# A change to a kernel

A Trainium2 kernel in raw Bass. Each change is traced through the code before it is run; then its result is given, and at the end why.

## The inputs

From the reference program:

~~~python
D_MODEL = 1024
BATCH = 1
SEQ = 128
DEPTH = 2
DEC_BATCH = 1
DEC_SEQ = 1024
PAST_LEN = 128
GRID_W = 64
Q_BLOCK = 128
ROPE_BASE = 10000.0
EPS = 1e-6
N_MIXERS = 4
GROUP_W = D_MODEL // N_MIXERS
D_MIX = N_MIXERS * GROUP_W
MLA_HEADS = 4
MLA_NOPE = 64
MLA_ROPE = 32
MLA_V = GROUP_W // MLA_HEADS
MLA_Q_RANK = D_MODEL // 4
MLA_KV_RANK = D_MODEL // 8
GQA_HEADS = 4
GQA_KV_HEADS = 2
GQA_HD = GROUP_W // GQA_HEADS
DIFF_HEADS = 4
DIFF_VD = GROUP_W // DIFF_HEADS
DIFF_HD = DIFF_VD // 2
HY_W = GROUP_W
HY_ORDER = 2
HY_CONV = 3
HY_EMB = 33
HY_BANDS = (HY_EMB - 1) // 2
HY_FFN = 64
HY_DECAY_MIN = 3.07
HY_DECAY_MAX = 15.35
SPLIT_SIZES = (MLA_Q_RANK, MLA_KV_RANK, MLA_ROPE, GROUP_W,
               GQA_HEADS * GQA_HD, GQA_KV_HEADS * GQA_HD, GQA_KV_HEADS * GQA_HD, GROUP_W,
               DIFF_HEADS * 2 * DIFF_HD, DIFF_HEADS * 2 * DIFF_HD, DIFF_HEADS * DIFF_VD, GROUP_W,
               3 * HY_W, GROUP_W)
P_IN = sum(SPLIT_SIZES)
~~~

The reference program's inputs, by name, type and shape:

~~~text
x_prompt: float32 [1, 128, 1024]
x_sample: float32 [1, 1024, 1024]
cache_mla_ckv: float32 [1, 2, 128, 128]
cache_mla_krope: float32 [1, 2, 128, 32]
cache_gqa_k: float32 [1, 2, 128, 2, 64]
cache_gqa_v: float32 [1, 2, 128, 2, 64]
cache_diff_k: float32 [1, 2, 128, 4, 64]
cache_diff_v: float32 [1, 2, 128, 4, 64]
c: float32 [1, 1024]
c_ctx: float32 [1024]
norm_pre: float32 [2, 1024]
norm_post: float32 [2, 1024]
ada_w: float32 [2, 1024, 3072]
ada_b: float32 [2, 3072]
w_in: float32 [2, 1024, 3488]
w_out: float32 [2, 1024, 1024]
mla_q_norm: float32 [2, 256]
mla_wq_b: float32 [2, 256, 384]
mla_kv_norm: float32 [2, 128]
mla_wkv_b: float32 [2, 128, 512]
gqa_q_norm: float32 [2, 64]
gqa_k_norm: float32 [2, 64]
diff_lq1: float32 [2, 32]
diff_lk1: float32 [2, 32]
diff_lq2: float32 [2, 32]
diff_lk2: float32 [2, 32]
diff_subln: float32 [2, 64]
hy_conv_w: float32 [2, 3, 768]
hy_conv_b: float32 [2, 768]
hy_fw1: float32 [2, 33, 64]
hy_fb1: float32 [2, 64]
hy_fw2: float32 [2, 64, 64]
hy_fb2: float32 [2, 64]
hy_fw3: float32 [2, 64, 1024]
hy_freq: float32 [2, 2, 64]
hy_decay: float32 [2, 256]
hy_bias: float32 [2, 2, 256]
~~~

## The kernel

This version passes the check below. Parts that the changes do not touch are left out, as marked.

~~~python
import math
from contextlib import ExitStack
import concourse.bass as bass
import numpy as np
from concourse import mybir
F32 = mybir.dt.float32
F32R = mybir.dt.float32r
ACT = mybir.ActivationFunctionType
ALU = mybir.AluOpType
AX = mybir.AxisListType
P = 128
D = 1024
KD = D // P
DEPTH = 2
NT = 8
TT = NT + 1
TOK = TT * P
CACHE, PROMPT = NT, NT + 1
NKEY = NT + 2
GW = 256
MLA_HEADS = 4
EPS = 1e-6
WC = 512
# ... lines 24 to 32 left out
PARTS = ((0, 512), (512, 512), (1024, 128))
# ... lines 34 to 42 left out
OT = W0 + 2 * KD * WC
FREE = OT + KD * TOK
# ... lines 45 to 58 left out
XV = OT
A_CSIL = SGH + 2 * D
F_FEAT, F_ARG, F_K = TI, TI + TOK, TI + 2 * TOK
# ... lines 62 to 64 left out
QA = FREE
KA = QA + 4 * TOK
VV = KA + 4 * NKEY * P
KB = VV + NKEY * GW
PT = KB + 4 * NKEY * P
SLOTS = {"mla": PT, "gqa": KB, "diff0": KB, "diff1": KB}
PROB = {"mla": PT + 4 * 1152, "gqa": KB + 8 * 1152, "diff0": PT, "diff1": PT}
DD = PT + 6 * 1152
DQ, LAMQ, LAMP = DD + 512, DD + 1024, DD + 1152
OE = PT + 7 * 1152
ATT_END = OE + GW
QB_MLA = OT + 2 * TOK
TH = {"mla": GATE_T, "gqa": PT + 5504, "diff": KB + 4 * 1152}
ZB = PT
# ... lines 79 to 81 left out
QS = CT + 384
ROPE_MLA = QS + 768
# ... lines 84 to 94 stand in the diff
NARENA = max(ATT_END, HY_END + GW)
STAGES = ["input", "hyena", "mla", "gqa", "diff0", "diff1 and out"]
PAIRS = {"mla": ((0, 1), (2, 3)), "gqa": ((0, 1), (2, 3)), "diff0": ((0, 1),), "diff1": ((0, 1),)}
DK = {"mla": 96, "gqa": 64, "diff0": 32, "diff1": 32}
OUT_TILE = {"mla": 0, "gqa": 2, "diff0": 4, "diff1": 5, "hy": 6}
MAPS = {"mla": 1, "gqa": 1, "diff0": 2, "diff1": 2}
NSLOT = {"mla": 4, "gqa": 8, "diff0": 4, "diff1": 4}
QUERY_TILES = {1: [(0, 1), (2, 3), (4, 5), (6, 7), (NT,)], 2: [(t,) for t in range(TT)]}
BLOCKS = {g: [(tiles, p) for tiles in QUERY_TILES[MAPS[g]] for p in range(len(PAIRS[g]))] for g in PAIRS}
# ... lines 104 to 106 left out
UNITS = {g: [(n, i, ti) for n, (tiles, p) in enumerate(BLOCKS[g]) for i in range(2) for ti in range(len(tiles))]
         for g in PAIRS}
# ... lines 109 to 115 stand in the diff
    return min(u for u, x in enumerate(UNITS[grp]) if x[0] == n)
def key_tiles(grp, n):
    return (PROMPT,) if BLOCKS[grp][n][0] == (NT,) else tuple(range(TT))
def pieces(grp, u):
    return 1 if key_tiles(grp, UNITS[grp][u][0]) == (PROMPT,) else 3
def piece_number(grp, u, j):
    return sum(pieces(grp, x) for x in range(u)) + j
# ... lines 123 to 165 left out
    def up(self, name, key=None, n=1):
        s = self.raw(name)
        self.count[name] += n
        self.mark[name, key] = self.count[name]
        return s, n
    def now(self, name):
        return self.raw(name), self.count[name]
    def at(self, name, key=None):
        return self.raw(name), (self.known[1][name, key] if self.known else 1)
    def all(self, name):
        return self.raw(name), (self.known[0][name] if self.known else 1)
class Banks:
# ... lines 178 to 181 left out
    def next(self):
        self.turn += 1
        return [self.turn % 8]
# ... lines 185 to 192 left out
    def claim(self, job, banks, drains=1):
# ... lines 194 to 199 left out
        assert job not in self.jobs, job
# ... lines 201 to 208 left out
    def full(self, job):
        return self.s.raw(f"bank{self.bank(job)}_filled"), (self.known[2][job][1] if self.known else 1)
    def drained(self, job):
        return self.s.up(f"bank{self.bank(job)}_drained", job)
    def emptied(self, job):
        return self.s.raw(f"bank{self.bank(job)}_drained"), (self.known[2][job][2] if self.known else 1)
def program(nc, I, outs, known=None):
    with ExitStack() as ctx:
        ctx.enter_context(nc.allow_non_contiguous_dma(reason="a few short parameter columns"))
        S = Signals(nc, ctx, known)
        K = Banks(S, known)
# ... lines 220 to 222 left out
        R = nc.alloc_sbuf_tensor_at("arena", [P, NARENA], F32, offset=arena_offset)
# ... lines 224 to 231 left out
        def at(off, *shape, parts=P, base=0):
            v = R[base:base + parts, off:off + int(np.prod(shape))]
            if len(shape) == 1:
                return v
            g = "abcd"[:len(shape)]
            return v.rearrange(f"p ({' '.join(g)}) -> p {' '.join(g)}", **dict(zip(g, shape)))
# ... lines 238 to 254 left out
        def B(job, n=512, parts=P):
            return bank[K.bank(job)][0:parts, 0:n]
# ... lines 257 to 262 left out
        def stage_value(k):
            return S.raw("stage_done"), 4 * k
# ... lines 265 to 275 left out
        def _(sp):
            def load(dst, src, name, key=None):
                sp.dma_start(dst, src).then_inc(*S.up(name, key, 16))
            sp.dma_start(ident[:, :], I["ident"]).then_inc(S.raw("constants"), 16)
            sp.dma_start(sel[:, :, :], I["sel"]).then_inc(S.raw("constants"), 16)
            sp.dma_start(craw[:, :, 0:1], I["c"].rearrange("o (k p) -> p k o", p=P)).then_inc(S.raw("constants"), 16)
            sp.dma_start(craw[:, :, 1:2], I["c_ctx"].rearrange("(o k p) -> p k o", p=P, o=1)).then_inc(S.raw("constants"), 16)
            sp.dma_start(halves[:, :], I["halves"]).then_inc(S.raw("constants"), 16)
            sp.dma_start(negt[:, :], I["negt"]).then_inc(S.raw("constants"), 16)
            with sp.Fori(0, DEPTH) as l:
# ... lines 286 to 348 left out
                load(at(TI, 4096), I["tab_i"], "inverse_table")
                chunk()
                sp.wait_ge(*S.at("product_made", 0))
                sp.wait_ge(*S.at("product_prompt", 0))
# ... lines 353 to 359 stand in the diff
                load(at(KVGAIN, P), row("mla_kv_norm"), "mla_params")
                load(at(CKEY_MLA, P), I["cache_mla_ckv"][0][bass.ds(l, 1)].rearrange("o p n -> (o p) n"), "mla_params")
                load(at(CROPE, 32), I["cache_mla_krope"][0][bass.ds(l, 1)].rearrange("o p n -> (o p) n"), "mla_params")
                sp.wait_ge(*S.at("state_ready", "mla"))
                sp.dma_start(outs["new_mla_ckv"][0][bass.ds(l, 1)].rearrange("o p n -> (o p) n"),
                             at(CKVOUT, P)).then_inc(*S.up("state_stored", ("mla", 0), 16))
                sp.dma_start(outs["new_mla_krope"][0][bass.ds(l, 1)].rearrange("o p n -> (o p) n"),
# ... lines 367 to 380 stand in the diff
                             at(ZB + 256, P)).then_inc(*S.up("state_stored", ("gqa", 0), 16))
                sp.dma_start(outs["new_gqa_v"][0][bass.ds(l, 1)].rearrange("o p h n -> (o p) (h n)"),
# ... lines 383 to 400 stand in the diff
                                 .rearrange("o p h n -> (o p) (h n)"),
                                 at(ZB + P, P)).then_inc(*S.up("state_stored", f"diff{part}", 16))
                    if part == 0:
                        sp.wait_ge(*K.emptied(("v", "diff", NT)))
                        sp.dma_start(outs["new_diff_v"][0][bass.ds(l, 1)].rearrange("o p h n -> (o p) (h n)"),
                                     at(VV + PROMPT * GW, GW)).then_inc(*S.up("values_stored", None, 16))
                chunk()
                chunk()
                sp.wait_ge(*S.at("scores", ("diff1", 2 * len(UNITS["diff1"]) - 1)))
                load(at(GR, 2 * D), gates_kept, "gate_rows_back")
                def store_x(t):
                    sp.wait_ge(*S.at("x_updated", t))
                    sp.dma_start(xs[bass.ds(l + 1, 1)][:, rows(t), :].rearrange("o p n -> (o p) n"),
# ... lines 414 to 432 left out
        def _(pe):
# ... lines 434 to 444 left out
            with pe.Fori(0, DEPTH) as l:
                def weights(c, j=0):
                    pe.wait_ge(*S.at(f"weights{SLOT[c, j]}_loaded", (c, j)))
# ... lines 448 to 557 left out
                def project(grp, kind, t, c, c0, n, banks):
                    job = (kind, grp, t)
                    ps = claim(job, banks)
                    for k in range(KD):
                        last = mm(ps[:, 0:n], hT[:, k, t * P:(t + 1) * P], W[:, SLOT[c, 0], k, c0:c0 + n],
                                  k == 0, k == KD - 1)
                    last.then_inc(*K.done(job))
                def gate(grp, c, c0, f, i, banks):
                    weights(c)
                    tok, n = PARTS[i]
                    ps = claim(("gate", grp, f, i), banks)
                    for k in range(KD):
                        last = mm(ps[:, 0:n], W[:, SLOT[c, 0], k, c0 + f * P:c0 + (f + 1) * P],
                                  hT[:, k, tok:tok + n], k == 0, k == KD - 1)
                    last.then_inc(*K.done(("gate", grp, f, i)))
                def prompt_values():
                    weights("diff_vg")
                    ps = claim(("v", "diff", NT), K.next())
                    for k in range(KD):
                        last = mm(ps[:, 0:GW], hT[:, k, NT * P:TT * P], W[:, SLOT["diff_vg", 0], k, 0:GW],
                                  k == 0, k == KD - 1)
                    last.then_inc(*K.done(("v", "diff", NT)))
# ... lines 580 to 594 left out
                for o in range(2):
# ... lines 596 to 606 left out
                    if o == 1:
                        pe.wait_ge(*K.emptied(("Yp", 0)))
# ... lines 609 to 631 left out
                    ps = claim(("Yp", o), K.next())
                    for ri in range(2):
                        last = mm(ps[:, 0:GW], ti[:, 0, ri, :], at(B3 + 4096 + ri * GW, GW), ri == 0, ri == 1)
                    last.then_inc(*K.done(("Yp", o)))
                def out_tile(grp, t, src, banks):
                    pe.wait_ge(*K.emptied(("Y", 1, t // 2) if t < NT else ("Yp", 1)))
                    ps = claim(("oT", grp, t), banks)
                    for i in range(src.shape[1] // P):
# ... lines 640 to 647 stand in the diff
                stage_end(pe)
                def diff_project(grp, i, banks):
                    ps = claim(("proj", grp, i), banks)
                    for k in range(KD):
                        w = W[:, SLOT["diff", 0], k, :].rearrange("p (a b n) -> p a b n", a=2, b=2)
                        last = mm(ps[:, 0:256], hT[:, k, i * P:(i + 1) * P], w[:, :, int(grp[4]), :],
                                  k == 0, k == KD - 1)
                    last.then_inc(*K.done(("proj", grp, i)))
                def attention(grp):
                    units, steps = UNITS[grp], tail_step(grp)
                    turned_by = {}
                    for u in range(len(units)):
                        for j in range(pieces(grp, u)):
                            turned_by[piece_number(grp, u, j)] = f"turned_{piece_engine(grp, u, j)}"
# ... lines 662 to 666 left out
                    def scores(x, chunk):
# ... lines 668 to 673 left out
                        for j, (c, w) in enumerate(parts):
# ... lines 675 to 684 left out
                            if j == len(parts) - 1:
                                last.then_inc(*S.up("scores", (grp, x)))
                    def turn(u, j):
# ... lines 688 to 698 left out
                        last.then_inc(*S.up("turned", (grp, number)))
                    def values(n):
# ... lines 701 to 703 left out
                        for kt in kts:
                            if kt == kts[0]:
                                take_bank(7, S.at("read_out", (grp, n)))
                                for eng in ("scalar", "vector"):
                                    own = [(u, j) for u in range(u0, u1 + 1) for j in range(pieces(grp, u))
                                           if piece_engine(grp, u, j) == eng]
                                    if own:
                                        pe.wait_ge(*S.at(f"turned_{eng}", (grp, piece_number(grp, *own[-1]))))
# ... lines 712 to 758 left out
                def out_product(t, half):
                    if (t, half) == (0, 0):
                        for x in range(2):
                            pe.wait_ge(*S.at("exps", ("diff1", 2 * len(UNITS["diff1"]) - 2 + x)))
                    for b, (n0, _) in enumerate(HEADS_NORMED):
                        if t == n0 and half == 0:
                            pe.wait_ge(*S.at("normed", ("diff1", b)))
# ... lines 766 to 770 left out
                def diff_attention(grp):
# ... lines 772 to 777 left out
                    def scores(u, s):
# ... lines 779 to 785 left out
                        last.then_inc(*S.up("scores", (grp, x)))
                    def turn(u, j):
# ... lines 788 to 795 left out
                        last.then_inc(*S.up("turned", (grp, number)))
                    def values(n):
                        kts = key_tiles(grp, n)
                        take_bank(7, S.at("read_out", (grp, n)))
                        if n == 0:
                            pe.wait_ge(*K.emptied(("v", "diff", NT)))
                            pe.wait_ge(*K.emptied(("v", grp, 1)))
                        pe.wait_ge(*S.at("turned_scalar", (grp, piece_number(grp, 2 * n + 1, pieces(grp, 2 * n + 1) - 1))))
# ... lines 804 to 822 left out
                    for g in range(steps):
# ... lines 824 to 841 left out
                            values(n)
                        if grp == "diff0" and g == len(units):
# ... lines 844 to 852 stand in the diff
                    pe.wait_ge(*S.at("latent", t))
                    ps = claim(("cT", t), K.next())
# ... lines 855 to 860 left out
                def mla_expand(t):
                    pe.wait_ge(*K.emptied(("cT", t)))
                    if t < TT:
                        ps = claim(("q", t), K.next())
# ... lines 865 to 867 left out
                    ps = claim(("kv", t), K.next())
                    mm(ps[:, :], at(CT + 2 * P, P), at(WKVB, 512)).then_inc(*K.done(("kv", t)))
                def mla_turn(t):
                    if t < TT:
                        pe.wait_ge(*S.at("q_roped", t))
                        ps = claim(("qT", t), K.next())
# ... lines 874 to 878 left out
                    ps = claim(("kT", t), K.next())
                    for h in range(MLA_HEADS):
# ... lines 881 to 889 stand in the diff
                    if i == 1:
                        pe.wait_ge(*S.at("mla_params"))
# ... lines 892 to 895 left out
                K.restart(AHEAD["gqa"])
                attention("mla")
                stage_end(pe)
                def parts_turned(grp, t):
                    pe.wait_ge(*S.at("split", (grp, t)))
                    src = split_buf[:, (t % 2) * 896:(t % 2) * 896 + SPLIT_W[grp]].bitcast(F32)
                    rows = 128 if grp == "gqa" else 96
                    if t < TT:
                        ps = claim(("qT", grp, t), K.next())
                        for i in range(4):
                            last = flip(ps[0:rows, i * P:(i + 1) * P], src[:, i * rows:(i + 1) * rows])
                        last.then_inc(*K.done(("qT", grp, t)))
                    ps = claim(("kT", grp, t), K.next())
                    for i in range(4):
                        c, n = (512 + 192 * (i // 2) + 128 * (i % 2), 128 - 64 * (i % 2)) if grp == "gqa" else \
                            (384 + i * 96, 96)
# ... lines 912 to 939 stand in the diff
                    K.restart(AHEAD["diff0"])
# ... lines 941 to 944 left out
                    if grp != "diff1":
# ... lines 946 to 952 left out
        def _(act):
# ... lines 954 to 957 left out
            act.dma_start(xs[0], I["x"]).then_inc(S.raw("x_copied"), 16)
            nc.scalar.activation(csil[:, :, :], craw[:, :, :], ACT.Tanh, scale=0.5).then_inc(S.raw("silu_ready"), 1)
            with act.Fori(0, DEPTH) as l:
# ... lines 961 to 975 left out
                for o in (1, 0):
# ... lines 977 to 986 left out
                    for a0 in range(4):
                        for p in range(2):
                            job = ("FE", o, a0, p)
                            act.wait_ge(*K.full(job))
                            nc.scalar.mul(at(B2 + (a0 * 2 + p) * 512, 512), B(job), 1.0 / N_SAMPLE
                                          ).then_inc(*K.drained(job))
# ... lines 993 to 995 left out
                    nc.scalar.mul(at(B2 + 4096, 512), B(("FEp", o)), 1.0 / N_PROMPT).then_inc(*K.drained(("FEp", o)))
                act.wait_ge(*K.emptied(("modT",)))
                act.wait_ge(*K.emptied(("gate_row", 1, 1)))
                for t in range(TT):
# ... lines 1000 to 1005 left out
                    last.then_inc(*K.drained(job))
# ... lines 1007 to 1012 left out
                for f in range(6):
# ... lines 1014 to 1016 left out
                    for i in range(3):
# ... lines 1018 to 1020 left out
                        nc.scalar.copy(dst, B(job, 512 if i < 2 else P)).then_inc(*K.drained(job))
# ... lines 1022 to 1024 left out
                    nc.scalar.activation(at(CU + (f % 2) * TOK, D), at(u + P, D), ACT.Identity,
                                         scale=hcw[:, f, 1:2], bias=hcw[:, f, 3:4])
                    nc.scalar.activation(at(CU + (f % 2) * TOK + D, P), at(u + 10 * P + 1, P), ACT.Identity,
                                         scale=hcw[:, f, 1:2], bias=hcw[:, f, 3:4]).then_inc(*S.up("middle_tap", f))
# ... lines 1029 to 1035 left out
                def half_tanh(grp, t, c0=0):
# ... lines 1037 to 1042 left out
                def gate_tanh(grp, f, i, order):
                    job, n, turn = ("gate", grp, f, i), PARTS[i][1], order.index((f, i))
                    act.wait_ge(*K.full(job))
                    if turn >= 2:
                        act.wait_ge(*K.emptied(("gate", grp, *order[turn - 2])))
                    if turn >= 1 and grp == "diff":
                        act.wait_ge(*K.emptied(("gate", grp, *order[turn - 1])))
                    nc.scalar.activation(at(TH[grp] + (turn % 2 if grp != "diff" else 0) * 512, n), B(job, n), ACT.Tanh,
                                         scale=0.5).then_inc(*S.up("half_tanh", (grp, f, i)))
                six = [(f, i) for f in range(2) for i in range(3)]
# ... lines 1053 to 1083 left out
                def attention(grp):
                    units = UNITS[grp]
                    def exps(x):
# ... lines 1087 to 1090 left out
                        if x >= 3:
                            act.wait_ge(*S.at("turned", (grp, piece_number(grp, x - 3, pieces(grp, x - 3) - 1))))
# ... lines 1093 to 1098 left out
                    def take(u, j):
# ... lines 1100 to 1106 left out
                        act.wait_ge(*S.at("turned", (grp, number)))
# ... lines 1108 to 1130 left out
                def diff_attention(grp):
                    units = UNITS[grp]
                    def exps(u, m):
                        x, parts = 2 * u + m, chunks(BLOCKS[grp][units[u][0]][0][0])
                        nk, w = len(parts), parts[0][1]
                        if m == 0:
                            buf = PROB[grp] + (u % 4) * 1152
                            if u >= 4:
                                act.wait_ge(*S.at("turned", (grp, piece_number(grp, u - 4, pieces(grp, u - 4) - 1))))
# ... lines 1140 to 1149 left out
                    def take(u, j):
                        if not (0 <= u < len(units) and j < pieces(grp, u)):
                            return
                        n, number = units[u][0], piece_number(grp, u, j)
# ... lines 1154 to 1156 left out
                        act.wait_ge(*S.at("turned", (grp, number)))
                        nc.scalar.copy(at(SLOTS[grp] + slot(grp, u) * 1152 + 512 * j, nk * P), bank[b][:, 0:nk * P]
                                       ).then_inc(*S.up("turned_scalar", (grp, number)))
                    def head_roots(b):
                        nq = P * (HEADS_NORMED[b][1] - HEADS_NORMED[b][0])
                        act.wait_ge(*S.at("squares_summed", (grp, b)))
                        nc.scalar.activation(at(DQ, nq), bank[7][:, 0:nq], ACT.Ln, scale=1.0 / 64
# ... lines 1164 to 1173 stand in the diff
                        nc.scalar.copy(at(VV, NKEY, GW)[:, 4 * half:4 * half + 4, c:c + P],
                                       B(job).rearrange("p (a n) -> p a n", a=4)).then_inc(*K.drained(job))
                    nc.scalar.preload_act_table_set("natural_log_exp_and_others")
                    for g in range(tail_step(grp)):
# ... lines 1178 to 1188 left out
                            take(g - 3, 2)
                        if g < len(units):
# ... lines 1191 to 1199 stand in the diff
                    job = ("v", "diff", NT)
                    act.wait_ge(*K.full(job))
                    nc.scalar.copy(at(VV + PROMPT * GW, GW), B(job, GW)).then_inc(*K.drained(job))
                for i in range(TT + 3):
                    if i < TT:
                        job, z = ("proj", "mla", i), ZB + (i % 2) * WC
# ... lines 1206 to 1209 left out
                        nc.scalar.copy(at(z, 416), B(job, 416)).then_inc(*K.drained(job))
# ... lines 1211 to 1216 left out
                    if 2 <= i <= TT + 1:
                        job, t = ("qT", i - 2), i - 2
                        if t < TT:
# ... lines 1220 to 1222 left out
                            nc.scalar.mul(q_parts[0:96, :, t * P:(t + 1) * P],
                                          B(job, parts=96).rearrange("p (h n) -> p h n", h=MLA_HEADS),
                                          DK["mla"] ** -0.5).then_inc(*S.up("q_high", t))
                    if 1 <= i <= TT + 1:
                        t = i - 1
                        if t < TT:
# ... lines 1229 to 1232 left out
                            nc.scalar.copy(at(QS, 384), B(job, 384)).then_inc(*K.drained(job))
# ... lines 1234 to 1240 left out
                        nc.scalar.copy(at(QS + 384, MLA_HEADS, 96)[:, :, 0:64], kv[:, :, 0:64]).then_inc(*K.drained(job))
# ... lines 1242 to 1248 left out
                act.wait_ge(*S.at("state_stored", "mla"))
                attention("mla")
                stage_end(act)
                for grp in ("gqa", "diff0", "diff1"):
                    rows, pn = (128, 512) if grp == "gqa" else (96, 256)
                    def parts_turned(t):
                        if t < TT:
                            job = ("qT", grp, t)
                            act.wait_ge(*K.full(job))
                            nc.scalar.copy(q_parts[0:rows, :, t * P:(t + 1) * P],
                                           B(job, parts=rows).rearrange("p (a n) -> p a n", a=4)).then_inc(*K.drained(job))
                        job, kt = ("kT", grp, t), CACHE if t == TT else key_tile(t)
                        act.wait_ge(*K.full(job))
                        if grp == "gqa":
                            ps = B(job).rearrange("p (a b n) -> p a b n", a=2, b=2)
                            kp = k_parts[:, :, kt * P:(kt + 1) * P].rearrange("p (a b) n -> p a b n", a=2)
                            nc.scalar.copy(kp[:, :, 0, :], ps[:, :, 0, :])
                            nc.scalar.copy(kp[0:64, :, 1, :], ps[0:64, :, 1, :]).then_inc(*K.drained(job))
# ... lines 1267 to 1274 stand in the diff
                            act.wait_ge(*K.full(job))
                            if i >= 2:
                                act.wait_ge(*S.at("split", (grp, i - 2)))
                            nz = 384 if grp == "gqa" else 256
                            ins = nc.scalar.copy(at(z, nz), B(job)[:, 0:nz])
# ... lines 1280 to 1294 stand in the diff
                        nc.scalar.activation(lamv[:, 2:4], lamv[:, 0:2], ACT.Exp).then_inc(*S.up("lambda_exps"))
                    act.wait_ge(*S.at("state_stored", grp))
# ... lines 1297 to 1300 left out
                    if grp != "diff1":
# ... lines 1302 to 1308 left out
        def _(v):
# ... lines 1310 to 1325 left out
            with v.Fori(0, DEPTH) as l:
                mod = at(A_MOD, 3072)
                def add_ada_bias(j):
                    v.wait_ge(*S.at("ada_params"))
                    v.wait_ge(*K.full(("ada", j)))
                    tt(mod[:, j * 512:(j + 1) * 512], B(("ada", j)),
                       at(A_ADAB + j * 512, 512), ALU.add).then_inc(*K.drained(("ada", j)))
# ... lines 1333 to 1336 left out
                for n in (1, 2):
                    for i, (c, w) in enumerate(PARTS):
# ... lines 1339 to 1342 left out
                        nc.vector.tensor_scalar(at(F_ARG + c, w, parts=64), B(job, w, 64), fwp[:, n - 1:n],
                                                fwp[:, n + 1:n + 2], ALU.add, ALU.mult).then_inc(*K.drained(job))
# ... lines 1345 to 1357 left out
                def modulation():
# ... lines 1359 to 1361 left out
                    nc.vector.scalar_tensor_tensor(mcol[:, KD:2 * KD, :], mt[:, KD:2 * KD, :], 1.0,
                                                   gpre[:, :].unsqueeze(2).to_broadcast([P, KD, 2]), ALU.add, ALU.mult
                                                   ).then_inc(*K.drained(("modT",)))
                def gate_rows():
                    for s in range(2):
                        for half in range(2):
                            job = ("gate_row", s, half)
                            v.wait_ge(*K.full(job))
                            tt(at(SGH + s * D + half * 512, 512), B(job), at(A_NPOST + half * 512, 512), ALU.mult
                               ).then_inc(*K.drained(job))
# ... lines 1372 to 1460 left out
                def gate_finish(grp, f, i, order, dst):
                    job, (tok, n), turn = ("gate", grp, f, i), PARTS[i], order.index((f, i))
                    v.wait_ge(*S.at("half_tanh", (grp, f, i)))
                    nc.vector.scalar_tensor_tensor(at(dst + f * TOK + tok, n),
                                                   at(TH[grp] + (turn % 2 if grp != "diff" else 0) * 512, n), 1.0,
                                                   B(job, n), ALU.add, ALU.mult).then_inc(*K.drained(job))
                six = [(f, i) for f in range(2) for i in range(3)]
# ... lines 1468 to 1535 left out
                def rope(x, heads, n, t, key, table, rot):
                    m = n // 4
                    tab = table + t * 2 * n
                    cos, sin = at(tab, n), at(tab + n, n)
                    t1 = at(rot, heads, n)
                    t2 = at(rot + heads * n, heads, n)
                    tt(t1, x, cos.unsqueeze(1).to_broadcast([P, heads, n]), ALU.mult)
                    for s in range(2):
                        for j in range(2):
                            a, b = (2 * s + j) * m, (2 * s + 1 - j) * m
                            last = tt(t2[:, :, a:a + m], x[:, :, b:b + m],
                                      sin[:, a:a + m].unsqueeze(1).to_broadcast([P, heads, m]), ALU.mult)
                    link(last)
                    link(tt(x, t1, t2, ALU.add), *key)
                def attention(grp):
                    units, tile0 = UNITS[grp], OUT_TILE[grp]
                    def maxima(x):
# ... lines 1553 to 1555 left out
                        v.wait_ge(*S.at("scores", (grp, x)))
# ... lines 1557 to 1559 left out
                    def take(u, j):
# ... lines 1561 to 1567 left out
                        v.wait_ge(*S.at("turned", (grp, number)))
# ... lines 1569 to 1599 left out
                def out_norm(t):
# ... lines 1601 to 1609 left out
                    for half in range(2):
                        job = ("y", t, half)
                        nc.vector.scalar_tensor_tensor(at(YN + (t % 2) * D + half * 512, 512), B(job), st[:, c + 2:c + 3],
                                                       at(GR + s * D + half * 512, 512), ALU.mult, ALU.mult
                                                       ).then_inc(*K.drained(job))
                def diff_attention(grp):
                    units = UNITS[grp]
                    def maxima(u, m):
                        x, parts = 2 * u + m, chunks(BLOCKS[grp][units[u][0]][0][0])
                        nk, w, b0 = len(parts), parts[0][1], 3 * (x % 2)
                        v.wait_ge(*S.at("scores", (grp, x)))
# ... lines 1621 to 1623 left out
                    def mix(u):
# ... lines 1625 to 1630 left out
                        nc.vector.scalar_tensor_tensor(p0, p1, c, p0, ALU.mult, ALU.add).then_inc(*S.up("mixed", (grp, u)))
                    def read_out(n):
                        v.wait_ge(*S.at("values", (grp, n)))
                        nc.vector.tensor_copy(at(DD + n % 4 * P, P), bank[7][:, 0:P]).then_inc(*S.up("read_out", (grp, n)))
                    def squares(b):
                        n0, n1 = HEADS_NORMED[b]
                        nu, c, d = 2 * (n1 - n0), 24 + 2 * n0 % 16, at(DD, (n1 - n0) * P)
                        s0 = st[:, c:c + nu].unsqueeze(2).to_broadcast([P, nu, 64])
# ... lines 1639 to 1649 stand in the diff
                        out = oT[:, OUT_TILE[grp], n0 * P:n1 * P]
                        v.wait_ge(*S.at("head_roots", (grp, b)))
                        link(tt(at(DD, nq), at(DD, nq), at(DQ, nq), ALU.mult))
                        nc.vector.scalar_tensor_tensor(out, at(DD, nq), gcol[:, :], out, ALU.mult, ALU.mult
                                                       ).then_inc(*S.up("normed", (grp, b)))
                    for g in range(tail_step(grp)):
# ... lines 1656 to 1662 left out
                        for n in due(grp, g):
                            if n >= 4 and n % 4 == 0:
                                v.wait_ge(*S.at("normed", (grp, n // 4 - 1)))
# ... lines 1666 to 1674 stand in the diff
                v.wait_ge(*S.at("mla_gains"))
                def latent_turned(t):
# ... lines 1677 to 1680 left out
                    if t == TT:
                        nc.vector.tensor_copy(at(CT + 2 * P, P), B(job)[:, 2 * P:3 * P]).then_inc(*K.drained(job))
# ... lines 1683 to 1686 left out
                    last.then_inc(*K.drained(job))
                for i in range(TT + 3):
                    if 1 <= i <= TT:
                        latent_turned(i - 1)
                    if i < TT:
# ... lines 1692 to 1699 left out
                        else:
                            tt(at(CKVOUT, P), at(z + GW, P), at(KVGAIN, P), ALU.mult).then_inc(*S.up("state_ready", "mla"))
# ... lines 1702 to 1705 left out
                    if 2 <= i <= TT + 2:
# ... lines 1707 to 1709 left out
                        if t < TT:
# ... lines 1711 to 1715 left out
                            ).then_inc(*K.drained(("qT", t)))
                        v.wait_ge(*S.at("k_high", t))
                        ks = slice(kt * P, (kt + 1) * P)
                        tt(k_low[0:96, :, ks], B(job, parts=96).rearrange("p (h n) -> p h n", h=MLA_HEADS),
                           k_parts[0:96, :, ks].bitcast(F32), ALU.subtract).then_inc(*K.drained(job))
# ... lines 1721 to 1729 left out
                def split(grp, t, x, q, k):
                    sp_t = split_buf[:, (t % 2) * 896:(t % 2) * 896 + SPLIT_W[grp]]
                    if t >= 2:
                        v.wait_ge(*K.full(("kT", grp, t - 2)))
                    n = 64 if grp == "gqa" else 32
                    if grp == "gqa":
                        qd = sp_t[:, 0:512].rearrange("p (a b n) -> p a b n", a=4, b=2)
                        kd = sp_t[:, 512:896].rearrange("p (a b n) -> p a b n", a=2, b=3)
                        qh, ql = qd[:, :, 0, :], qd[:, :, 1, :]
                    else:
                        qd = sp_t[:, 0:384].rearrange("p (a b n) -> p a b n", a=4, b=3)
                        kd = sp_t[:, 384:768].rearrange("p (a b n) -> p a b n", a=4, b=3)
                        qh, ql = qd[:, :, 0, :], qd[:, :, 1, :]
                    nk = kd.shape[1]
                    scale = DK[grp] ** -0.5
                    if q is not None:
                        nc.vector.tensor_scalar(qh, q, scale, None, ALU.mult)
                        if grp != "gqa":
                            nc.vector.tensor_scalar(qd[:, :, 2, :], q, scale, None, ALU.mult)
                    nc.vector.tensor_copy(kd[:, :, 1, :], k)
                    link(nc.vector.tensor_copy(kd[:, :, 0, :], k))
                    if q is not None:
                        nc.vector.scalar_tensor_tensor(ql, q, scale, qh.bitcast(F32), ALU.mult, ALU.subtract)
                    tt(kd[:, :, 2, :], k, kd[:, :, 0, :].bitcast(F32), ALU.subtract).then_inc(*S.up("split", (grp, t)))
                for grp, nh, n in (("gqa", 6, 64), ("diff0", 8, 32), ("diff1", 8, 32)):
                    if grp != "diff1":
# ... lines 1756 to 1761 stand in the diff
                            link(tt(at(LAMP + 32 * i, 32), q[:, 2 * i, :], q[:, 2 * i + 1, :], ALU.mult))
                        nc.vector.tensor_reduce(lamv[:, 0:2], at(LAMP, 2, 32), AX.X, ALU.add).then_inc(*S.up("lambda_sums"))
                        link(nc.vector.tensor_scalar(gcol[:, :], gcol[:, :], lamv[:, 5:6], 0.5, ALU.mult, ALU.mult))
                    for i in range(TT + 1):
# ... lines 1766 to 1772 stand in the diff
                        if grp == "gqa":
                            r6 = st[:, 8 * (i % 2):8 * (i % 2) + 6]
                            link(tt(at(SQ, 384), at(z, 384), at(z, 384), ALU.mult))
                            link(nc.vector.tensor_reduce(r6, at(SQ, 6, 64), AX.X, ALU.add))
                            rstd(("heads", i), (r6, 64))
# ... lines 1778 to 1794 stand in the diff
                        link(tt(lamv[:, 6:7], lamv[:, 6:7], lamv[:, 4:5], ALU.subtract))
                    if grp == "gqa":
# ... lines 1797 to 1799 left out
                    if grp != "diff1":
# ... lines 1801 to 1806 left out
        def _(pool):
# ... lines 1808 to 1817 left out
            with pool.Fori(0, DEPTH) as l:
# ... lines 1819 to 1865 left out
                nc.gpsimd.tensor_copy(at(OT, 2 * TOK), at(SG_MLA, 2 * TOK)).then_inc(*S.up("mla_gate_moved"))
                pool.wait_ge(*S.at("mla_params"))
                for t in range(TT + 1):
# ... lines 1869 to 1872 left out
                    elif t == NT:
                        pool.wait_ge(*K.emptied(("proj", "mla", t)))
# ... lines 1875 to 1896 left out
def tables():
# ... lines 1898 to 1911 left out
    rope = np.concatenate([c32, s32, c64, s64], -1).astype(f)
# ... lines 1913 to 1919 left out
    order = token.T.reshape(-1)
# ... lines 1921 to 1965 left out
~~~

## The check

Each version is built for the chip and then run in the instruction-level simulator with its race detector on. The run must end, and the outputs must be finite and agree with the reference within bounds. A version can fail by a data race, a semaphore race, a deadlock, NaN or inf, wrong values, a read of memory that it has not written, or a refusal by the build. The simulator fills memory that was never written with NaN and refuses most reads of bytes that still belong to an earlier tile.

## Change 1, to the kernel above

~~~diff
--- before.py
+++ after.py
@@ -84,11 +84,13 @@
 KVGAIN = ROPE_MLA + NT * 64
 CKEY_MLA, CROPE, CKVOUT, ROT_MLA, SQ_MLA = KVGAIN + 128, KVGAIN + 256, KVGAIN + 288, KVGAIN + 416, KVGAIN + 672
 SPLIT = ZB + 2 * WC
-ROPE_GQA = ROPE_DIFF = SPLIT + 2 * 896
-CKEY = ROPE_GQA + NT * 128
-ROT = CKEY + 128
+ROPE_GQA = OT + 4 * TOK
+GAINS = ROPE_GQA + NT * 128
+ROPE_DIFF = (DQ + 128, SPLIT + 2 * 896)
+CKEY_DIFF = SPLIT + 2 * 896 + NT * 128
+CKEY = {"gqa": GAINS + 384, "diff0": CKEY_DIFF, "diff1": CKEY_DIFF}
+ROT = CKEY_DIFF + 128
 SQ = ROT + 768
-GAINS = SQ + 384
 XN = (TI, TI + D, TI + 2 * D, TI + 3 * D, A_DEC, A_DEC + D)
 RING = len(XN)
 XR, GR, YN = FREE, FREE + 3 * D, FREE + 5 * D
@@ -109,7 +111,7 @@
 KEY_CHUNKS = ((0, 384), (384, 384), (768, 384))
 SPLIT_W = {"gqa": 896, "diff0": 768, "diff1": 768}
 N_CONST = 6
-AHEAD = {"mla": 2, "gqa": 2, "diff0": 3, "diff1": 3}
+AHEAD = {"mla": 1, "gqa": 2, "diff0": 3, "diff1": 3}
 def last_unit(grp, n):
     return max(u for u, x in enumerate(UNITS[grp]) if x[0] == n)
 def first_unit(grp, n):
@@ -353,7 +355,7 @@
                 sp.wait_ge(*S.at("spectrum1_kept"))
                 load(at(HS, 4608), spectrum_kept, "spectrum1_back")
                 chunk()
-                sp.wait_ge(*stage_value(2))
+                sp.wait_ge(*K.full(("Yp", 1)))
                 load(at(ROPE_MLA, NT, 64), I["rope"][:, :, 0:64], "mla_params")
                 load(at(WQB, 2, 384), lay("mla_wq_b").rearrange("o (k p) n -> p (o k) n", p=P), "mla_params")
                 load(at(WKVB, 512), lay("mla_wkv_b").rearrange("o p n -> (o p) n"), "mla_params")
@@ -367,14 +369,15 @@
                              at(ZB + 384, 32)).then_inc(*S.up("state_stored", "mla", 16))
                 chunk()
                 chunk()
-                sp.wait_ge(*stage_value(3))
+                sp.wait_ge(*S.at("scores", ("mla", len(UNITS["mla"]) - 1)))
                 load(at(ROPE_GQA, NT, 128), I["rope"][:, :, 64:192], "gqa_params")
                 for h in range(4):
                     load(at(GAINS + 64 * h, 64), row("gqa_q_norm"), "gqa_params")
                 for h in range(2):
                     load(at(GAINS + 256 + 64 * h, 64), row("gqa_k_norm"), "gqa_params")
-                load(at(CKEY, P), I["cache_gqa_k"][0][bass.ds(l, 1)].rearrange("o p h n -> (o p) (h n)"), "gqa_params")
-                load(at(VV + CACHE * GW, P), I["cache_gqa_v"][0][bass.ds(l, 1)].rearrange("o p h n -> (o p) (h n)"), "gqa_params")
+                load(at(CKEY["gqa"], P), I["cache_gqa_k"][0][bass.ds(l, 1)].rearrange("o p h n -> (o p) (h n)"), "gqa_params")
+                sp.wait_ge(*stage_value(3))
+                load(at(VV + CACHE * GW, P), I["cache_gqa_v"][0][bass.ds(l, 1)].rearrange("o p h n -> (o p) (h n)"), "gqa_values")
                 sp.wait_ge(*S.at("state_ready", "gqa"))
                 sp.wait_ge(*K.emptied(("proj", "gqa", NT)))
                 sp.dma_start(outs["new_gqa_k"][0][bass.ds(l, 1)].rearrange("o p h n -> (o p) (h n)"),
@@ -383,18 +386,20 @@
                              at(VV + PROMPT * GW, P)).then_inc(*S.up("state_stored", "gqa", 16))
                 chunk()
                 chunk()
-                sp.wait_ge(*stage_value(4))
+                load(at(ROPE_DIFF[0], NT, 64), I["rope"][:, :, 0:64], "diff_rope", 0)
                 for half in range(2):
                     load(gcol[64 * half:64 * half + 64, :], lay("diff_subln").rearrange("o k -> k o"), "diff_params")
                 for i, v in enumerate(("diff_lq1", "diff_lk1", "diff_lq2", "diff_lk2")):
                     load(at(LAMQ + 32 * i, 32), row(v), "diff_params")
                 load(lamv[:, 4:6], row("lam_init"), "diff_params")
-                load(at(VV + CACHE * GW, GW), I["cache_diff_v"][0][bass.ds(l, 1)].rearrange("o p h n -> (o p) (h n)"), "diff_params")
+                sp.wait_ge(*stage_value(4))
+                load(at(VV + CACHE * GW, GW), I["cache_diff_v"][0][bass.ds(l, 1)].rearrange("o p h n -> (o p) (h n)"), "diff_values")
                 for part in range(2):
                     if part == 1:
-                        sp.wait_ge(*stage_value(5))
-                    load(at(ROPE_DIFF, NT, 64), I["rope"][:, :, 0:64], "diff_rope", part)
-                    load(at(CKEY, P), I["cache_diff_k"][0][bass.ds(l, 1)][:, :, 2 * part:2 * part + 2, :]
+                        sp.wait_ge(*S.at("turned", ("diff0", piece_number("diff0", 14, 2))))
+                        load(at(ROPE_DIFF[1], NT, 64), I["rope"][:, :, 0:64], "diff_rope", 1)
+                        sp.wait_ge(*S.at("turned", ("diff0", piece_number("diff0", 15, 2))))
+                    load(at(CKEY_DIFF, P), I["cache_diff_k"][0][bass.ds(l, 1)][:, :, 2 * part:2 * part + 2, :]
                          .rearrange("o p h n -> (o p) (h n)"), f"diff{part}_cache")
                     sp.wait_ge(*S.at("state_ready", f"diff{part}"))
                     sp.dma_start(outs["new_diff_k"][0][bass.ds(l, 1)][:, :, 2 * part:2 * part + 2, :]
@@ -640,8 +645,7 @@
                         last = flip(ps[:, i * P:(i + 1) * P], src[:, i * P:(i + 1) * P])
                     last.then_inc(*K.done(("oT", grp, t)))
                 weights("mla")
-                for t in range(AHEAD["mla"]):
-                    project("mla", "proj", t, "mla", 0, 416, [6 + t])
+                project("mla", "proj", 0, "mla", 0, 416, [7])
                 for t in range(TT):
                     out_tile("hy", t, zv[:, t, 2, :], K.front())
                 K.restart(0)
@@ -844,9 +848,7 @@
                             pe.wait_ge(*S.at("exps", (grp, 2 * g - 2)))
                             pe.wait_ge(*S.at("exps", (grp, 2 * g - 1)))
                         if grp == "diff0" and len(units) <= g < len(units) + 3:
-                            gate("diff", "diff_vg", GW, 1, g - len(units), [3 + g - len(units)])
-                        if grp == "diff0" and len(units) + 2 <= g < len(units) + 5:
-                            diff_project("diff1", g - len(units) - 2, [g - len(units) - 2])
+                            diff_project("diff1", g - len(units), [g - len(units)])
                         if grp == "diff1" and g in OUT_AHEAD:
                             out_product(*OUT_AHEAD[g])
                 def mla_latent(t):
@@ -881,9 +883,11 @@
                         last = flip(ps[0:96, h * P:(h + 1) * P], at(QS + 384 + h * 96, 96))
                     last.then_inc(*K.done(("kT", t)))
                 for i in range(TT + 3):
+                    if i == 0:
+                        project("mla", "proj", 1, "mla", 0, 416, K.next())
                     if 1 <= i <= TT + 1:
                         mla_latent(i - 1)
-                    if AHEAD["mla"] <= i < TT:
+                    if 1 < i < TT:
                         project("mla", "proj", i, "mla", 0, 416, K.next())
                     if 2 <= i <= TT + 2:
                         mla_turn(i - 2)
@@ -912,28 +916,27 @@
                         last = flip(ps[0:n, i * P:(i + 1) * P], src[:, c:c + n])
                     last.then_inc(*K.done(("kT", grp, t)))
                 for grp in ("gqa", "diff0", "diff1"):
-                    chunk_name = grp[:4]
-                    if grp != "diff1":
-                        weights(chunk_name)
-                    for i in range(TT + 1):
+                    vg = "gqa_gate" if grp == "gqa" else "diff_vg"
+                    vg0, f = (0, 0) if grp == "gqa" else (GW, int(grp[4]))
+                    gate(grp[:4], vg, vg0, f, 0, K.next())
+                    for i in range(1, TT + 1):
+                        if i == TT:
+                            gate(grp[:4], vg, vg0, f, 1, K.next())
+                        parts_turned(grp, i - 1)
                         t = i + AHEAD[grp] - 1
-                        if AHEAD[grp] <= t < TT and grp == "gqa":
+                        if t < TT and grp == "gqa":
                             project(grp, "proj", t, grp, 0, 512, K.next())
-                        elif AHEAD[grp] <= t < TT:
+                        elif t < TT:
                             diff_project(grp, t, K.next())
-                        if i >= 1:
-                            parts_turned(grp, i - 1)
+                        elif t == TT and grp == "diff0":
+                            prompt_values()
+                    gate(grp[:4], vg, vg0, f, 2, K.next())
                     if grp == "gqa":
-                        for f in range(2):
-                            for i in range(3):
-                                gate("gqa", "gqa_gate", 0, f, i, K.next())
-                    if grp == "diff0":
-                        prompt_values()
                         for i in range(3):
-                            gate("diff", "diff_vg", GW, 0, i, K.next())
+                            gate("gqa", "gqa_gate", 0, 1, i, K.next())
                     parts_turned(grp, TT)
                     if grp != "diff1":
-                        pe.wait_ge(*S.at(f"{chunk_name}_params"))
+                        pe.wait_ge(*S.at(f"{grp[:4]}_values"))
                     pe.wait_ge(*K.emptied(("qT", grp, NT)))
                     pe.wait_ge(*K.emptied(("kT", grp, NT)))
                     pe.wait_ge(*K.emptied(("kT", grp, TT)))
@@ -1164,10 +1167,6 @@
                                              ).then_inc(*S.up("roots_begun", (grp, b)))
                         act.wait_ge(*S.at("roots_begun", (grp, b)))
                         nc.scalar.activation(at(DQ, nq), at(DQ, nq), ACT.Exp, scale=-0.5).then_inc(*S.up("head_roots", (grp, b)))
-                    def tanh_ahead(i):
-                        act.wait_ge(*K.full(("gate", "diff", 1, i)))
-                        nc.scalar.activation(at(QA + 512 * i, PARTS[i][1]), B(("gate", "diff", 1, i), PARTS[i][1]), ACT.Tanh,
-                                             scale=0.5).then_inc(*S.up("half_tanh", ("diff", 1, i)))
                     def keep_samples(half):
                         job, c = ("v", grp, half), P * int(grp[4])
                         act.wait_ge(*K.full(job))
@@ -1191,9 +1190,6 @@
                             exps(g, 1)
                         if g == 1:
                             keep_samples(0)
-                        if grp == "diff0" and g == len(units) + 2:
-                            for i in range(3):
-                                tanh_ahead(i)
                         if grp == "diff1" and g in OUT_AHEAD:
                             out_square(*OUT_AHEAD[g])
                 def keep_prompt_values():
@@ -1267,8 +1263,7 @@
                         else:
                             nc.scalar.copy(k_parts[0:96, :, kt * P:(kt + 1) * P],
                                            B(job, parts=96).rearrange("p (a n) -> p a n", a=4)).then_inc(*K.drained(job))
-                    if grp == "gqa":
-                        act.wait_ge(*S.at("gqa_params"))
+                    order = six if grp == "gqa" else [(int(grp[4]), i) for i in range(3)]
                     for i in range(TT + 1):
                         if i < TT:
                             job, z = ("proj", grp, i), ZB + (i % 2) * WC
@@ -1280,15 +1275,14 @@
                             if grp == "gqa":
                                 ins = nc.scalar.copy(at(VV + key_tile(i) * GW, P), B(job)[:, 384:512])
                             ins.then_inc(*K.drained(job))
+                        if i == 0:
+                            gate_tanh(grp[:4], *order[0], order)
                         if i >= 1:
                             parts_turned(i - 1)
-                    if grp == "gqa":
-                        for f, i in six:
-                            gate_tanh("gqa", f, i, six)
                     if grp == "diff0":
                         keep_prompt_values()
-                        for i in range(3):
-                            gate_tanh("diff", 0, i, [(0, i) for i in range(3)])
+                    for f, i in order[1:]:
+                        gate_tanh(grp[:4], f, i, order)
                     parts_turned(TT)
                     if grp == "diff0":
                         act.wait_ge(*S.at("lambda_sums"))
@@ -1639,11 +1633,6 @@
                         nc.vector.scalar_tensor_tensor(at(TH["diff"], nu, 64), s0, 64 * EPS, s0, ALU.mult, ALU.mult)
                         v.wait_ge(*S.at("read_out", (grp, n1 - 1)))
                         tt(at(DQ, (n1 - n0) * P), d, d, ALU.mult).then_inc(*S.up("head_squares", (grp, b)))
-                    def gate_ahead(i):
-                        job, (tok, n) = ("gate", "diff", 1, i), PARTS[i]
-                        v.wait_ge(*S.at("half_tanh", ("diff", 1, i)))
-                        nc.vector.scalar_tensor_tensor(at(OT + 5 * TOK + tok, n), at(QA + 512 * i, n), 1.0, B(job, n),
-                                                       ALU.add, ALU.mult).then_inc(*K.drained(job))
                     def head_norm(b):
                         n0, n1 = HEADS_NORMED[b]
                         nq = (n1 - n0) * P
@@ -1666,9 +1655,6 @@
                             read_out(n)
                         for b in normed(g):
                             squares(b)
-                        if grp == "diff0" and g == len(units) + 3:
-                            for i in range(3):
-                                gate_ahead(i)
                         if grp == "diff1" and g in (20, 22):
                             out_norm((g - 20) // 2)
                 v.wait_ge(*S.at("mla_params"))
@@ -1756,6 +1742,8 @@
                         v.wait_ge(*S.at(f"{grp[:4]}_params"))
                     if grp != "gqa":
                         v.wait_ge(*S.at("diff_rope", int(grp[4])))
+                    order = six if grp == "gqa" else [(int(grp[4]), i) for i in range(3)]
+                    og = OT + (2 if grp == "gqa" else 4) * TOK
                     if grp == "diff0":
                         q = at(LAMQ, 4, 32)
                         for i in range(2):
@@ -1766,7 +1754,7 @@
                         if i == TT:
                             if grp != "gqa":
                                 v.wait_ge(*S.at(f"{grp}_cache"))
-                            split(grp, TT, CKEY, None, at(CKEY, P // n, n))
+                            split(grp, TT, CKEY[grp], None, at(CKEY[grp], P // n, n))
                             continue
                         z = ZB + (i % 2) * WC
                         v.wait_ge(*K.emptied(("proj", grp, i)))
@@ -1778,17 +1766,15 @@
                             link(tt(at(z, 6, 64), at(z, 6, 64), r6.unsqueeze(2).to_broadcast([P, 6, 64]), ALU.mult))
                             link(tt(at(z, 384), at(z, 384), at(GAINS, 384), ALU.mult))
                         if i < NT:
-                            rope(at(z, nh, n), nh, n, i, ("vector_step", None), ROPE_GQA if grp == "gqa" else ROPE_DIFF, ROT)
+                            rope(at(z, nh, n), nh, n, i, ("vector_step", None), ROPE_GQA if grp == "gqa" else ROPE_DIFF[int(grp[4])], ROT)
                         nq = 4
                         split(grp, i, z, at(z, nq, n), at(z + nq * n, nh - nq, n))
                         if i == NT:
                             nc.vector.memset(st[:, 72:73], 0.0).then_inc(*S.up("state_ready", grp))
-                    if grp == "gqa":
-                        for f, i in six:
-                            gate_finish("gqa", f, i, six, OT + 2 * TOK)
-                    elif grp == "diff0":
-                        for i in range(3):
-                            gate_finish("diff", 0, i, [(0, i) for i in range(3)], OT + 4 * TOK)
+                        if i == 0:
+                            gate_finish(grp[:4], *order[0], order, og)
+                    for f, i in order[1:]:
+                        gate_finish(grp[:4], f, i, order, og)
                     if grp == "diff0":
                         v.wait_ge(*S.at("lambda_exps"))
                         link(tt(lamv[:, 6:7], lamv[:, 3:4], lamv[:, 2:3], ALU.subtract))
~~~

### Trace

1. The diff, in order.
   - Constants: `ROPE_GQA`, `GAINS` and the gqa cache key move into OT. `ROPE_DIFF` becomes a pair, `CKEY` a dict, and `ROT` and `SQ` shift. `AHEAD["mla"]` goes 2 to 1.
   - SP, mla: the wait before the mla loads becomes the fill of job `("Yp", 1)`.
   - SP, gqa: parameter loads start after the last mla scores. The V cache goes behind stage 3 under `gqa_values`.
   - SP, diff: rope 0, `gcol`, `LAMQ` and `lamv` load before stage 4. The V cache load is named `diff_values`. Rope 1 and the diff1 cache key wait for turns of diff0 units 14 and 15.
   - PE: one mla projection ahead, in bank 7. Projection 1 is at i == 0. The diff1 gates leave the diff0 tail, and gates interleave with projections in all three groups.
   - ACT and Vector: `tanh_ahead` and `gate_ahead` go. `gate_tanh` and `gate_finish` run once at i == 0 and the rest after the loop.
   - Vector: `CKEY[grp]` and `ROPE_DIFF[int(grp[4])]` are the new operands.

2. The gqa parameters in OT. TOK = 9·128 = 1152. `ROPE_GQA = OT + 4608` takes NT·128 = 1024 floats, to OT+5632. `GAINS` takes 384, to OT+6016, and the cache key takes 128, to OT+6144. That lies in OT tiles 4 and 5.
   Who else holds these bytes? `QB_MLA = OT + 2304`; if four heads of TOK sit there, they reach OT+6912. Their readers in attention are the mla score products, and SP now waits for `S.at("scores", ("mla", len(UNITS["mla"]) - 1))`, which is raised on the last product itself. The Trainium skill's TensorE page has matmuls complete in program order, so earlier score products are done too.
   The next writer of tile 4 is diff0's `gate_finish` at OT+4·TOK. It is a Vector instruction in the diff0 pass, after the gqa pass on Vector. This placement closes.

3. The shifted scratch. SPLIT = PT+1024, and two 896 buffers end at PT+2816. `ROPE_DIFF[1]` is PT+2816..3328 and `CKEY_DIFF` is PT+3328..3456. `ROT` is PT+3456..4224 for six heads of 64 twice. `SQ` is PT+4224..4608. `TH["gqa"]` is PT+5504..6528. No two of them meet.

4. Rope 1 during diff0 attention. Does it hit live probabilities? `PROB["diff0"] = PT`, with buffer u % 4 of 1152 floats. Buffer 2 is PT+2304..3456, which holds both `ROPE_DIFF[1]` and `CKEY_DIFF`. Diff blocks are nine tiles of one pair, so there are 18 units. Unit 14 is the last in buffer 2. Unit 15 uses buffer 3, and units 16 and 17 use buffers 0 and 1. Unit 14 is in block 7, so it has 3 pieces, and SP waits for piece 2 of unit 14. This is the turn that frees buffer 2, so the placement closes.

5. Rope 0 during the gqa stage. `DD = PT + 6912`, hence DQ = PT+7424 and `ROPE_DIFF[0] = DQ + 128` = PT+7552.
   `load(at(ROPE_DIFF[0], NT, 64), ...)` writes 8·64 = 512 floats, PT+7552..8064.
   Against gqa attention: `PROB["gqa"] = KB + 9216`. PT = KB + 4·11·128 = KB+5632, so this is PT+3584. The `x >= 3` reuse wait implies three buffers, ending at PT+7040. `OE` starts at PT+8064. Neither touches the table.

6. Is the table disjoint from the other early diff loads? `LAMQ = DD + 1024` = PT+7936. The loop `load(at(LAMQ + 32 * i, 32), row(v), "diff_params")` writes i = 0: 7936..7968, i = 1: 7968..8000, i = 2: 8000..8032, i = 3: 8032..8064.
   The rope table ends at 8064, so its last 128 floats, PT+7936..8064, are exactly LAMQ. In `rope`, `tab = table + t * 2 * n` with n = 32 gives t = 0 at 7552, t = 5 at 7872..7936, t = 6 at 7936..8000 and t = 7 at 8000..8064. The two last tiles' cosines and sines share bytes with the four lambda vectors.

7. Does anything order the two writes? SP issues the rope load, then two short `gcol` loads, then the four `LAMQ` loads. Among these lines there is no `wait_ge`. The rope load counts on `diff_rope` and the others on `diff_params`; Vector waits for both afterwards, which orders reads behind writes but not write against write.
   The Trainium skill's DMA page states that two DMAs on one queue are not ordered in their writes, and that the completion semaphore is the only order. So two unordered DMA writes land on the same SBUF bytes, in every layer.
   Before the change the rope table was at SPLIT+1792 = PT+2816 and did not meet LAMQ, so the collision is new.

8. The consequence in values, whichever lands last. If the lambda rows win, rope at t = 6 and 7 multiplies q and k of diff0 by lambda parameters. If the table wins, `tt(at(LAMP + 32 * i, 32), q[:, 2 * i, :], ...)` multiplies table entries and lambda is wrong. No completion order gives both readers their data. The numbers stay finite in either case as far as the lines show.

9. The gate order, for a cycle. PE issues gate 0 after the first projections. ACT drains projection 0 and then takes `gate_tanh(order[0])`. Vector finishes it after `split` of tile 0, and PE's `parts_turned(grp, 0)` needs that split, which precedes the gate on Vector. At i == TT, PE issues gate 1 before `parts_turned(grp, 8)`; with eight rotating banks it needs an older job drained, and the older turns are drained by ACT and Vector without gate 1. The claim bodies are left out, but no cycle appears in the printed waits.

10. Renamed signals. `gqa_values` is waited for by PE through `f"{grp[:4]}_values"`, and diff0 gives `diff_values`. The removed ACT wait on `gqa_params` guarded no parameter bytes that ACT reads in the printed lines. Vector keeps `f"{grp[:4]}_params"`. Rope 1 is waited for as `("diff_rope", 1)`. Each name has a writer before its reader.

11. Weighing. Steps 2, 4, 9 and 10 close on the printed lines. Steps 6 and 7 do not: `ROPE_DIFF[0]` and `LAMQ` share 128 floats per partition, both written by SP DMAs with no wait between. This is met on every schedule, and the race detector should meet it before any output is compared. Wrong values would be the form of the failure if the detector took one queue's writes as ordered. The forecast is a data race between the rope table load and the lambda loads.

Verdict before the run: it fails with a data race (chance of passing: 4 in 100).

### Result

The version failed with a data race.

~~~text
RaceCondition: Single-core race (core 0)
WRITE(arena_49) without proper synchronization with prior op WRITE(arena_49) that updates diff_rope to 16, but this WRITE only waited on diff_rope >= 0. Both are SDMA packets (numbered per (queue, engine) ring, over the whole run, in the order their producers registered them): prior is packets on HWDGE queue of SP (qSPDynamicHW) engines 0,1,2,3,4,5,6,7,8,9,10,11,12,13,14,15 (#76 on engine 0); current is packets on HWDGE queue of SP (qSPDynamicHW) engines 0,1,2,3,4,5,6,7,8,9,10,11,12,13,14,15 (#79 on engine 0): same ring (engine 0), but no packet from #76 up to (not including) #79 carries DMB o [cut]
Prior Instruction I-341 :  SP DMACopy out=[dt.float32@arena_49_set+51584:[[52352, 128], [64, 8], [1, 64]]] in=[dt.float32@in_rope_set:[[192, 1024], [1, 1], [1, 64]]] queue=qSPDynamicHW mode=Copy oob_is_err=True cce_op=AluOpType.bypass single_packet=False ant_dge_precooked=False  update:S[diff_rope]+=16
Current Instruction I-348 :  SP DMACopy out=[dt.float32@arena_49_set+51968:[[52352, 128], [1, 32]], R64[SP_bcreg0_lo:SP_bcreg0_hi]] in=[dt.float32@in_diff_lq1_set:R[SP_tmp_346][[0, 128], [1, 32]], R64[SP_bcreg0_lo:SP_bcreg0_hi]] queue=qSPDynamicHW mode=Copy oob_is_err=True cce_op=AluOpType.bypass single_packet=False ant_dge_precooked=True  update:S[diff_params]+=16
~~~

## Trying a fix

Steps 6 and 7 found it. Prior I-341 writes the rope table at 51584; current I-348 writes `diff_lq1` at 51968, 384 floats later, inside the table's 512. Starting the table at `DQ` ends it exactly at `LAMQ`, with both loads still early.

~~~diff
--- before.py
+++ after.py
@@ -87,5 +87,5 @@
 ROPE_GQA = OT + 4 * TOK
 GAINS = ROPE_GQA + NT * 128
-ROPE_DIFF = (DQ + 128, SPLIT + 2 * 896)
+ROPE_DIFF = (DQ, SPLIT + 2 * 896)
 CKEY_DIFF = SPLIT + 2 * 896 + NT * 128
 CKEY = {"gqa": GAINS + 384, "diff0": CKEY_DIFF, "diff1": CKEY_DIFF}
~~~

The table becomes PT+7424..7936, disjoint from `LAMQ` at PT+7936..8064. The 128 newly taken floats lie above the gqa probabilities, which likely end at PT+7040, and their mla use is over after stage 3. `DQ` is first written in diff0 attention, after Vector's rope reads. The arena total stays. The main risk is a second fault hidden behind the first, in left-out bank claims or weight chunk waits. Chance of passing: 82 in 100.

The patched version failed with a data race.

~~~text
RaceCondition: Single-core race (core 0)
WRITE(arena_49) without proper synchronization with prior op WRITE(arena_49) that updates diff_rope to 16, but this WRITE only waited on diff_rope >= 0. The prior op is SDMA packets on HWDGE queue of SP (qSPDynamicHW) engines 0,1,2,3,4,5,6,7,8,9,10,11,12,13,14,15 (#76 on engine 0).
Prior Instruction I-341 :  SP DMACopy out=[dt.float32@arena_49_set+51456:[[52352, 128], [64, 8], [1, 64]]] in=[dt.float32@in_rope_set:[[192, 1024], [1, 1], [1, 64]]] queue=qSPDynamicHW mode=Copy oob_is_err=True cce_op=AluOpType.bypass single_packet=False ant_dge_precooked=False  update:S[diff_rope]+=16
[cut]
~~~

### A second try, on top of the first

The first fault is gone, but the first patch fell short: it moved the table onto bytes that another operation writes. Prior I-341 is still the rope load, now at 51456, which is PT+7424. The current instruction is cut. The message no longer calls both SDMA packets, so a compute write during gqa attention is likely, perhaps from left-out scratch above the probabilities. The change's early load set this off: it precedes `stage_value(4)`. The table can take bytes outside attention scratch. The gqa parameters end at OT+6144, and tile 5 ends at OT+6912. Its mla use is over after stage 3, diff0's gate writes only OT+4608..5760, and diff1's gate comes after the reads. OT+6144..6656 holds the table, and OT+6656..6784 holds `LAMQ`, which had the same early exposure.

~~~diff
--- before.py
+++ after.py
@@ -71,5 +71,5 @@
 PROB = {"mla": PT + 4 * 1152, "gqa": KB + 8 * 1152, "diff0": PT, "diff1": PT}
 DD = PT + 6 * 1152
-DQ, LAMQ, LAMP = DD + 512, DD + 1024, DD + 1152
+DQ, LAMQ, LAMP = DD + 512, OT + 6656, DD + 1152
 OE = PT + 7 * 1152
 ATT_END = OE + GW
@@ -87,5 +87,5 @@
 ROPE_GQA = OT + 4 * TOK
 GAINS = ROPE_GQA + NT * 128
-ROPE_DIFF = (DQ, SPLIT + 2 * 896)
+ROPE_DIFF = (GAINS + 512, SPLIT + 2 * 896)
 CKEY_DIFF = SPLIT + 2 * 896 + NT * 128
 CKEY = {"gqa": GAINS + 384, "diff0": CKEY_DIFF, "diff1": CKEY_DIFF}
~~~

Both early loads leave the attention scratch, so no write there can meet them. Together they take 640 of the 768 floats left in OT tile 5. The printed gqa gates write tiles 2 and 3, and Vector reads both loads before diff1's gate overwrites tile 5. The arena total stays. The remaining risks are a left-out user of tile 5 during gqa and a hidden fault in bank or weight order. Chance of passing: 77 in 100.

The patched version passed the check.

The run confirms that the placement passes; it was not run on a chip. The patch cures the fault and gives up no early load. Both tries guessed at left-out lines. "likely end at PT+7040" is false: NKEY is 10, so three gqa buffers reach PT+7552. No "left-out scratch" is needed. That a probability write met the load is inferred: the message cuts the current instruction, and the count of three rests on the `x >= 3` wait, since the lines that place the buffers are left out. "the same early exposure" is false: `LAMQ` lay above them.

## Why change 1 failed

Writes of two DMAs on one ring have no order without a completion wait, as the Trainium skill's page on DMA bandwidth and descriptors says. Before the change the two places were disjoint, so no wait was needed.

The first try met a second rule: bytes loaded before `stage_value(4)` must also be clear of gqa attention's buffers, unless a wait orders the load against the accesses to them. `PROB["gqa"]` is KB+9216 and PT is KB+5120, so three buffers of 1152 span PT+4096..7552. A table at PT+7424 takes the last 128 floats of the third. SP's printed waits before the load are for earlier stages, `state_ready` and the projection of gqa, and none of them orders the load against probability writes in that attention. The change's own start, PT+7552, was clear of them.

A chip would be harmed by the change as first made. Whichever write landed last, either rope at t = 6 and 7 or the lambda products would read the other's data. That follows from the code (not run).

The trace in hindsight. Steps 6 and 7 decided it, with the right bytes and the right missing order.

Step 1 is false: "`ROT` and `SQ` shift". Before and after the change `ROT` is SPLIT + 2·896 + NT·128 + 128 and `SQ` is `ROT` + 768, so neither moves.

Step 3 is false: "`CKEY_DIFF` is PT+3328..3456". The code adds NT·128 = 1024, which gives PT+3840..3968. `ROT` is then PT+3968..4736 and `SQ` PT+4736..5120, still clear of `TH["gqa"]`.

Step 4 is false: "which holds both". The cache key lies in buffer 3, PT+3456..4608, and is guarded by the wait on unit 15.

Step 5 is false: "PT = KB + 4·11·128 = KB+5632". NKEY is 10. The three gqa buffers therefore end exactly where the change put the table, which left no room to move it down, as the first try did.

Step 2 guessed the extent of `QB_MLA`, and step 9 leaned on left-out claim bodies. The patched version keeps those arrangements and passed the check in the simulator.

To carry over. When a table is moved into scratch and its load is issued earlier, compute its end from its full shape and compare it with every other buffer loaded, written or read in the same stretch. The writes of two DMAs that SP or ACT issue are unordered, on one queue as on two, unless a completion wait stands before the second is issued.
